# A change to a kernel

A Trainium2 kernel in raw Bass. Each change is traced through the code before it is run; then its result is given, and at the end why.

## The inputs

From the reference program:

~~~python
D_MODEL = 1024
BATCH = 1
SEQ = 1024
DEPTH = 1
N_META = 16
D_CONV = D_MODEL
CONV_WIDTH = 31
HG_HEADS = 8
HG_DK = 128
HG_DV = D_MODEL // HG_HEADS
D_HK = HG_HEADS * HG_DK
D_HV = HG_HEADS * HG_DV
CHUNK = 64
EPS = 1e-6
SPLIT_SIZES = (D_CONV, D_CONV, D_CONV, D_HK, D_HK, D_HV, D_HV, D_MODEL, D_MODEL)
D_IN = D_CONV * 3 + D_HK * 2 + D_HV * 2 + D_MODEL * 2
_first_inputs = first_inputs
_narrow_inputs = first_inputs
LEFT_CHUNKS = 8
BAND = (LEFT_CHUNKS + 1) * CHUNK
ATT_HEAD_DIM = 64
ATT_HEADS = D_MODEL // 128
ATT_WIDTH = ATT_HEADS * ATT_HEAD_DIM
REL_CLIP = 128
CONV_CH = D_MODEL // 4
CONV_K = 3
SG_WIDTH = D_MODEL // 4
SG_GROUPS = 4
SG_GROUP_DIM = SG_WIDTH // SG_GROUPS
SG_BLOCK = 128
GROUP_DIM = 64
MIX_WIDTH = ATT_WIDTH + CONV_CH + SG_WIDTH
N_GROUPS = MIX_WIDTH // GROUP_DIM
IN_WIDTH = 3 * ATT_WIDTH + 3 * CONV_CH + 2 * SG_WIDTH
D_FF = 4 * D_MODEL
_first_inputs_2 = second_inputs
_narrow_inputs_2 = second_inputs
D_MIX = D_MODEL
OFF_Q = 0
def setup_inputs(seed=0):
    out = dict(first_inputs(seed))
    for name, value in second_inputs(seed + 1).items():
        if name != "x":
            out[name + "_2"] = value
    for name, value in third_inputs(seed + 2).items():
        if name != "x":
            out[name + "_3"] = value
    return out
def setup_inputs(seed=0):
    import zlib
    import numpy as np
    out = dict(_drawn_inputs(seed))
    spreads = {}
    factors = {'rel_bias_2': 2.765}
    for name, (base, spread) in spreads.items():
        noise = np.random.default_rng([zlib.crc32(name.encode()), seed]).standard_normal(out[name].shape)
        drawn = base * np.exp(spread * noise) if base else spread * noise
        out[name] = __import__('jax').numpy.asarray(drawn.astype(out[name].dtype))
    for name, factor in factors.items():
        out[name] = (out[name] * factor).astype(out[name].dtype)
    return out
~~~

## The kernel

This version passes the check below. Parts that the changes do not touch are left out, as marked.

~~~python
from contextlib import ExitStack
import numpy as np
import concourse.bass as bass
from concourse import mybir
F = mybir.dt.float32
FR = mybir.dt.float32r
I32 = mybir.dt.int32
ACT = mybir.ActivationFunctionType
ALU = mybir.AluOpType
AX = mybir.AxisListType.X
ADD, SUB, MUL, MAX, MIN = ALU.add, ALU.subtract, ALU.mult, ALU.max, ALU.min
COPY, SQUARE, EXP, SQRT = ACT.Copy, ACT.Square, ACT.Exp, ACT.Sqrt
P = 128
D_MODEL = 1024
T = 1024
KT = 8
META = 16
TM = T + META
TAPS = 31
HIST = TAPS - 1
EPS = 1e-6
# ... lines 22 to 26 left out
BAND = 640
# ... lines 28 to 47 left out
SGU, QKV, SHORT, OUT2, MLP2 = 100, 108, 120, 126, 138
# ... lines 49 to 58 left out
def down_at(base, g, j, hf=0):
# ... lines 60 to 66 left out
POOL_ORDER = (0, 1, 2, 6, 7, 3, 4, 5)
# ... lines 68 to 72 left out
    def tick(self, *key, by=1):
        self.n += by
        assert not self.draft or key not in self.at, key
        self.at[key] = self.n
        return self.sem, by
    def __call__(self, *key):
        return self.sem, (self.at.get(key, 1) if self.draft else self.at[key])
class Transfers:
    def __init__(self, signals):
        self.signals, self.n = signals, 0
    def turn(self):
        s = self.signals[self.n % len(self.signals)]
        self.n += 1
        return s, (s.sem, s.n) if s.n else None
# ... lines 87 to 93 left out
        self.loaded, self.stored = self.loads.done, self.stores.done
        self.hi, self.lo = new("weight_hi"), new("weight_lo")
        self.gemm, self.h_used = new("product_done"), new("tile_used")
        self.h_hi, self.h_lo_v, self.h_lo_p = new("tile_hi"), new("tile_lo_dve"), new("tile_lo_pool")
        self.ev, self.ev_v = new("evacuated_act"), new("evacuated_dve")
        self.sq, self.acc_v, self.acc_p = new("squares"), new("sums_dve"), new("sums_pool")
        self.tok, self.root, self.inv = new("token_sums"), new("token_roots"), new("token_inverses")
        self.bc, self.row, self.nrm = new("rows_spread"), new("rows_kept"), new("normed")
# ... lines 102 to 107 left out
        self.gn_pe, self.gn_act, self.gn_dve = new("group_sums"), new("group_act"), new("group_dve")
        self.at_pe, self.at_act, self.at_dve = new("attention_products"), new("attention_act"), new("attention_dve")
        self.sc_dve = new("short_conv_dve")
# ... lines 111 to 114 left out
class Banks:
    def __init__(self, aps):
        self.aps, self.freed, self.n, self.at = list(aps), [None] * len(aps), 0, {}
    def take(self, key, until):
        s = self.n % len(self.aps)
        self.n += 1
        old, self.freed[s], self.at[key] = self.freed[s], until, self.aps[s]
        return self.aps[s], old
    def of(self, *key):
        return self.at[key]
    def only(self, *aps):
        self.aps, self.freed, self.n = list(aps), [None] * len(aps), 0
class Side:
    def __init__(self):
        self.jobs = []
    def turn(self, n=1):
        for _ in range(n):
            if self.jobs:
                try:
                    next(self.jobs[0])
                except StopIteration:
                    self.jobs.pop(0)
    def add(self, job):
        self.jobs.append(job)
        return job
    def finish(self, job):
        while job in self.jobs:
            self.turn()
# ... lines 143 to 145 left out
def pause(n):
    for _ in range(n):
        yield
# ... lines 149 to 154 left out
def flat(ap):
    return ap.rearrange("p a b -> p (a b)")
# ... lines 157 to 163 left out
def program(nc, A, tables, draft):
# ... lines 165 to 168 left out
    def sb(name, shape, dt=F, scope=ctx):
        return scope.enter_context(nc.sbuf_tensor(name, shape, dt))
# ... lines 171 to 173 left out
    hh = sb("hh", [P, KT, TM], FR)
    hl = sb("hl", [P, KT, TM], FR)
# ... lines 176 to 179 left out
    O = X = MX = Y = B0 = sb("B0", [P, KT, T])
    psum = ctx.enter_context(nc.psum_tensor("psum", [P, 8, 512], F))
# ... lines 182 to 202 left out
    with ExitStack() as s:
        Cb = sb("Cb", [P, KT, T], F, s)
        av = sb("av", [P, 2, HIST + T], F, s)
# ... lines 206 to 211 left out
    with ExitStack() as s:
        qa = sb("qa", [P, 2, T], F, s)
        ka = sb("ka", [P, 2, T], F, s)
        va = sb("va", [P, 2, T], F, s)
        oa = sb("oa", [P, 8, 128], F, s)
        bias = sb("bias", [P, 2, BAND], F, s)
# ... lines 218 to 225 stand in the diff
        sgw = sb("sgw", [P, 4, 128], F, s)
        sgc = sb("sgc", [P, 3, 256], F, s)
# ... lines 228 to 239 left out
    with ExitStack() as s:
# ... lines 241 to 245 left out
        row = sb("row", [4, 2, T], F, s)
# ... lines 247 to 270 left out
    def V(name, i=0, n=1):
        return vec[:, VECS[name][0] + i:VECS[name][0] + i + n]
# ... lines 273 to 275 left out
    ident, ones = C("ident"), C("ones")
    selA8 = C("selA8").rearrange("p (h m) -> p h m", h=8)
    selB8 = C("selB8", 8).rearrange("p (h m) -> p h m", h=8)
# ... lines 279 to 291 stand in the diff
    def spent(i):
        return c.gemm(i, 1 if i in DOWN else 0)
    def free_tile(ver, k):
        last = POOL_ORDER[-1] if ver == "cat" else KT - 1
# ... lines 296 to 298 left out
    def side_of(ap, hf):
        return ap[:, hf * 512:(hf + 1) * 512]
    def on_pool(ver, k):
        return k in GP_TILES and (ver, k) != ("mix", 5)
    def gn_sq(k):
# ... lines 304 to 313 stand in the diff
    def up_buf(tmp6, u):
# ... lines 315 to 328 left out
    def xr_of(m, *hf):
        if not hf:
            return av[:, m % 2, 0:T]
        n = m - 4 + 4 * hf[0]
        return av[:, n // 2 % 2, n % 2 * 512:n % 2 * 512 + 512]
    def square_of(m):
# ... lines 335 to 342 stand in the diff
    CAT_ORDER = (0, 1, 2, 6, 7, 5, 3, 4)
    POOLS = (3, 2, 1, 0)
    def mixed(k):
        return c.at_act("mx", k) if k < 4 else c.gn_dve("y", k - 4, 1)
    def tensor():
        pe = nc.tensor
        side = Side()
        def grab(ring, key, until):
            x, old = ring.take(key, until)
            if old:
                pe.wait_ge(*old)
            return x
        split_in = set()
        def three(pr, hd, i, k, kw, first, final, xh, xl, off, halves=(0, 1)):
            s = i % 2
            if (i, kw // 4) not in split_in:
                split_in.add((i, kw // 4))
                pe.wait_ge(*c.lo(i, kw // 4))
            a, b = wh[:, s, kw * 128:(kw + 1) * 128], wl[:, s, kw * 128:(kw + 1) * 128]
            if hd is not None:
                parts = [(pr[:, j, 0:REST], HEAD + j * REST, REST) for j in range(2)]
                lead = [(hd[:, 0:HEAD], 0, HEAD)]
                groups = [parts, lead] if first else [parts + lead]
            else:
                groups = [[(pr[:, j, :], off + j * 512, 512) for j in halves]]
            for g in groups:
                for n, (w, x) in enumerate(((a, xh), (b, xh), (a, xl))):
                    for out, c0, width in g:
                        ins = pe.matmul(out, w, x[:, k, c0:c0 + width], start=first and n == 0, stop=final and n == 2)
            return ins
        def gemm(i, until, lead=None, ready=None, last=False, order=tuple(range(KT))):
            pr = grab(pairs, (i, 0), until)
            hd = grab(head, (i,), lead) if lead else None
            for n, k in enumerate(order):
                if ready:
                    pe.wait_ge(*low_done(ready, k))
                ins = three(pr, hd, i, k, k, n == 0, n == KT - 1, hh, hl, META)
                if last and n < KT - 1:
                    ins.then_inc(*c.h_used.tick(i, k))
                if n < KT - 1:
                    side.turn()
            ins.then_inc(*c.gemm.tick(i, 0))
            side.turn()
        def gemm_half(i, hf, until, ver=None):
            pr = grab(pairs, (i, 0), until)
            for k in range(KT):
                if ver:
                    pe.wait_ge(*low_done(ver, k, hf))
                ins = three(pr, None, i, k, k, k == 0, k == KT - 1, hh, hl, META, (hf,))
                if k < KT - 1:
# ... lines 393 to 398 stand in the diff
                k = order[n]
                if n == 0:
                    prs[e] = grab(pairs, (i + e, 0), untils[e])
# ... lines 402 to 417 left out
        def spread(st, slot, meta=False):
# ... lines 419 to 524 left out
        job = None
# ... lines 526 to 564 left out
        job = None
# ... lines 566 to 615 left out
        for hf in range(2):
# ... lines 617 to 620 left out
        def group_norm(ks):
# ... lines 622 to 632 left out
            for k in ks:
                for g in range(2):
                    x = grab(aux, ("gb", k, g), c.gn_dve("y", k, g))
                    pe.wait_ge(*c.gn_dve("r", ks[0], g))
                    pe.matmul(x, selB4[:, k, :], R[:, g * 512:(g + 1) * 512],
                              start=True, stop=True).then_inc(*c.gn_pe.tick("row", k, g))
                yield
        def spatial():
# ... lines 641 to 650 left out
            for m in range(2):
                for g in range(2):
                    x = grab(aux, ("mix", m, g), c.sp_dve("add", m, g))
                    pe.wait_ge(*c.sp_dve("b", 7))
                    for b_ in range(4):
                        for n in range(2):
                            ins = pe.matmul(x[64 * n:64 * n + 64, b_ * 128:(b_ + 1) * 128],
                                            vg[:, 4 * g + b_, (2 * m + n) * 64:(2 * m + n + 1) * 64],
                                            sgw[:, 2 * m + n, :], start=True, stop=True)
                    ins.then_inc(*c.sp_pe.tick("mix", m, g))
                    yield
# ... lines 662 to 726 stand in the diff
            for n in range(4):
                until = c.ev("sv", n, hf) if n < 2 else c.ev("su", n - 2, hf)
                gemm_half(SGU + 4 * hf + n, hf, until, "nx2" if n == 0 else None)
            if hf == 0:
# ... lines 731 to 754 stand in the diff
        duo(OUT2, "mix", [c.ev_v("x2", 0), c.ev_v("x2", 1)], order=MIX_ORDER)
# ... lines 756 to 770 left out
        for hf in range(2):
# ... lines 772 to 816 left out
        for hf in range(2):
            last_downs(MLP2, hf, hdh, hdl)
            side.add(rest_square("n6", hf))
        for hf in range(2):
# ... lines 821 to 900 left out
        job = None
# ... lines 902 to 948 left out
        for hf in range(2):
# ... lines 950 to 976 left out
    def scalar():
        se = nc.scalar
        side = Side()
        done = [0]
        def split(n):
            while done[0] <= min(n, NSLAB - 1):
                i = done[0]
                done[0] += 1
                s = i % 2
                se.wait_ge(*c.weight_in[s](i))
                if i >= 2:
                    se.wait_ge(*spent(i - 2))
                se.activation(wh[:, s, :], raw[:, s, :], COPY).then_inc(*c.hi.tick(i))
        def slab(i):
            split(i + 1)
            side.turn(KT)
# ... lines 993 to 1010 left out
        def roots(st, slot, func, meta=False, **kw):
# ... lines 1012 to 1118 left out
        job = None
# ... lines 1120 to 1204 left out
        job = None
# ... lines 1206 to 1275 left out
        def squares_out(m, *hf):
            se.wait_ge(*c.ev_v("out", m, *hf))
            for n, (st, scale) in enumerate((("o1", 1.0), ("o2", V("final_g", m)))):
                dst, x = out_square(m, n), X[:, m, :]
                if m > 3:
                    se.wait_ge(*(c.acc_v(st, 4, *hf) if m == 7 else c.acc_v(st, m - 3)))
                    dst, x = side_of(dst, *hf), side_of(x, *hf)
                se.activation(dst, x, SQUARE, scale=scale).then_inc(*c.sq.tick(st, m, *hf))
        def roots_out(hf):
            ra, rb = (rr[:, z, 4 * hf:4 * hf + 4] for z in range(2))
            se.wait_ge(*c.tok("o", hf))
            se.activation(ra, aux.of("tok", "o", hf)[:, 0:4], SQRT, scale=1.0 / 1024,
                          bias=EPS).then_inc(*c.root.tick("o1", hf))
# ... lines 1289 to 1314 left out
        def group_norm(ks, ready, slot_free, rows_free):
            for n, k in enumerate(ks):
                se.wait_ge(*ready[n])
                se.wait_ge(*slot_free[n])
                se.activation(gn_sq(k), MX[:, 4 + k, :], SQUARE).then_inc(*c.gn_act.tick("sq", k))
                yield
            se.wait_ge(*c.gn_pe("sum", ks[-1]))
            if rows_free:
                se.wait_ge(*rows_free)
            for g in range(2):
                se.activation(group_rows(ks)[:, g * 512:(g + 1) * 512], aux.of("gs", ks[0], g)[0:8, :], SQRT,
                              scale=1.0 / 64, bias=EPS).then_inc(*c.gn_act.tick("root", ks[0], g))
            yield from pause(5 + len(ks))
        def spatial():
            for g in range(2):
                yield from pause(2 if g == 0 else 5)
                for m in range(2):
                    se.wait_ge(*c.sp_pe("t", m, g))
                    se.activation(vg[:, 4 * g:4 * g + 4, 128 * m:128 * (m + 1)], chunks(aux.of("sv", m, g), 4),
                                  COPY).then_inc(*c.sp_act.tick("t", m, g))
# ... lines 1335 to 1337 left out
            se.activation(bag[:, :, 1:2], bag[:, :, 1:2], SQRT, scale=1.0, bias=EPS).then_inc(*c.sp_act.tick("sd"))
            yield
            yield from pause(8 + 8 + 4)
            yield from group_norm([2, 3], [c.sp_dve("mul", 0, 1), c.sp_dve("mul", 1, 1)],
# ... lines 1342 to 1382 stand in the diff
            x = pairs.of(i, 0)[:, hf, :]
            if n < 2:
                se.activation(vg[:, 4 * hf:4 * hf + 4, 128 * m:128 * (m + 1)], chunks(x, 4),
                              ACT.Gelu).then_inc(*c.ev.tick("sv", m, hf))
            else:
                se.wait_ge(*c.stored("xs", 6 + m, hf))
                se.activation(side_of(MX[:, 6 + m, :], hf), x, ACT.Gelu).then_inc(*c.ev.tick("su", m, hf))
# ... lines 1390 to 1395 left out
        job = side.add(spatial())
        for n in range(4):
            slab(SGU + 4 + n)
            gates_in(n, 1)
        for j in range(4):
# ... lines 1401 to 1441 stand in the diff
        high("mix", 7, MX[:, 7, :], mixed(7))
        duo(OUT2)
        side.drain()
        def square(st, m, ready, *hf):
            se.wait_ge(*ready)
            dst, x = square_5(st, m), X[:, m, :]
# ... lines 1448 to 1451 left out
            if hf:
                dst, x = side_of(dst, *hf), side_of(x, *hf)
            se.activation(dst, x, SQUARE).then_inc(*c.sq.tick(st, m, *hf))
        def half_mean_root(st, hf):
            se.wait_ge(*c.tok(st, hf))
            se.activation(rr[:, 0, 4 * hf:4 * hf + 4], aux.of("tok", st, hf)[:, 0:4], SQRT, scale=1.0 / 1024,
                          bias=EPS).then_inc(*c.root.tick(st, hf))
        def mlp_high(k, hf):
            half_high("ff2", k, hf, half_slot(xn, k), c.nrm("ff2", k, hf))
        def relu_half(base, tmp6, u, hf):
            se.wait_ge(*c.gemm(base + 4 * hf + u, 0))
            if 4 * hf + u > 5:
                se.wait_ge(*c.ml_dve("lo", base, u - 2, 0))
            se.activation(up_half(tmp6, u, hf), pairs.of(base + 4 * hf + u, 0)[:, hf, :],
                          ACT.Relu).then_inc(*c.ev.tick("up", base, u, hf))
        def first_ups(base, tmp6, xh, high):
            def up_high(u, hf):
                se.wait_ge(*c.ml_dve("sq", base, u, hf))
# ... lines 1470 to 1530 left out
        for hf, tiles in ((0, ((), (), (), ())), (1, ((), (0, 1), (2, 3, 4), (5, 6)))):
# ... lines 1532 to 1624 left out
        job = side.add(mlstm(0))
# ... lines 1626 to 1752 left out
    def vector():
        ve = nc.vector
        side = Side()
# ... lines 1756 to 1766 left out
        def inverse(st, slot, meta=False):
# ... lines 1768 to 1797 left out
        ve.tensor_tensor(lbv[:, 0, :], lbv[:, 1, :], lbv[:, 2, :], ADD).then_inc(*c.small.tick("sum"))
# ... lines 1799 to 1847 left out
                        ve.tensor_tensor(dst, src, m, MUL).then_inc(*c.hg_dve.tick("A", h, lv, g))
# ... lines 1849 to 1903 left out
        job = None
# ... lines 1905 to 1942 left out
            def add(k):
                ve.wait_ge(*c.sq("cs", k))
                if k > 1:
                    ve.wait_ge(*c.acc_v("cs", k - 1))
                ve.tensor_tensor(accc[:, :], accc[:, :], tmp[:, (23 + k) % 3, :], ADD).then_inc(*c.acc_v.tick("cs", k))
# ... lines 1948 to 1979 left out
        job = None
# ... lines 1981 to 2124 left out
                    ve.scalar_tensor_tensor(y, y, V("gg2", 4 + k), aux.of("gb", k, g), MUL,
                                            MUL).then_inc(*c.gn_dve.tick("y", k, g))
                yield
        def spatial():
# ... lines 2129 to 2137 left out
            ve.reciprocal(bag[:, :, 1:2], bag[:, :, 1:2]).then_inc(*c.sp_dve.tick("inv"))
            yield
            ve.wait_ge(*c.sp_dve("inv"))
            ve.wait_ge(*c.loaded("sgc"))
            for i in range(8):
# ... lines 2143 to 2145 left out
                ve.tensor_tensor(vg[:, i, :], vg[:, i, :], sgc[:, 0, :], MUL).then_inc(*c.sp_dve.tick("g", i))
                ve.wait_ge(*c.sp_dve("g", i))
                ve.tensor_tensor(vg[:, i, :], vg[:, i, :], sgc[:, 1, :], ADD).then_inc(*c.sp_dve.tick("b", i))
                yield
            yield from pause(8)
            for m in range(2):
                for g in range(2):
# ... lines 2153 to 2156 left out
                    ve.tensor_tensor(chunks(u, 4), chunks(aux.of("mix", m, g), 4),
                                     sgc[:, 2:3, m * 128:(m + 1) * 128].to_broadcast([P, 4, 128]),
                                     ADD).then_inc(*c.sp_dve.tick("add", m, g))
                    ve.wait_ge(*c.ev("su", m, g))
                    ve.wait_ge(*c.sp_dve("add", m, g))
# ... lines 2162 to 2211 stand in the diff
                         C("tri").rearrange("p (o t) -> p o t", o=1).to_broadcast([P, 4, 128]),
                         MUL).then_inc(*c.sp_dve.tick("ws"))
        ve.memset(zb[:, 0:2], 0.0).then_inc(*c.sp_dve.tick("pad"))
# ... lines 2215 to 2221 stand in the diff
            yield from group_norm([m])
        for m in range(2):
# ... lines 2224 to 2232 stand in the diff
            for n in (1, 2):
                ve.wait_ge(*c.sc_dve("tap", m, n - 1))
                key = ("tap", m, 1) if n == 1 else ("c", m)
# ... lines 2236 to 2242 stand in the diff
                    low("mix", k, MX[:, k, :])
            ve.wait_ge(*c.ev("bg", m))
            ve.wait_ge(*c.sc_dve("c", m))
            ve.tensor_tensor(y, y, gt[:, 0, :], MUL).then_inc(*c.sc_dve.tick("y", m))
# ... lines 2247 to 2252 left out
        def mixed_in(m, *hf):
            i, x, b = OUT2 + m + (4 * hf[0] if hf else 0), X[:, m, :], xb_of(m)
            ve.wait_ge(*c.gemm(i, 0))
            ve.wait_ge(*c.loaded("xb", m))
# ... lines 2257 to 2260 left out
        def add_mean_square(st, m, *hf):
            acc, y = acc5[:, :], square_5(st, m)
            ve.wait_ge(*c.sq(st, m, *hf))
# ... lines 2264 to 2311 left out
            ve.tensor_tensor(q, q, q, MUL).then_inc(*c.ml_dve.tick("sq", base, u, *hf))
            ve.wait_ge(*c.ml_act("hi", base, u, *hf))
            ve.tensor_tensor(xl, q, fp(xh), SUB).then_inc(*c.ml_dve.tick("lo", base, u, *hf))
# ... lines 2315 to 2344 left out
        for hf, tiles in ((0, {}), (1, {2: (0, 1), 3: (2,), 4: (3, 4), 5: (5,), 6: (6, 7)})):
# ... lines 2346 to 2399 left out
            ve.tensor_scalar(i_, i_, -1.0, None, MUL).then_inc(*c.gt_dve.tick("nm"))
# ... lines 2401 to 2507 left out
        job = None
# ... lines 2509 to 2531 left out
                ve.tensor_tensor(q[:, w:], src[:, w:], src[:, 0:T - w], ADD).then_inc(*c.pl_dve.tick("sum", g, t))
# ... lines 2533 to 2678 left out
            ve.tensor_tensor(x, x, aux.of("row", "m2", hf), SUB).then_inc(*c.nrm.tick("m2", k, hf))
# ... lines 2680 to 2753 left out
        side = Side()
        done = [0]
        def split(n):
            while done[0] <= min(n, NSLAB - 1):
                i = done[0]
                done[0] += 1
                s = i % 2
                gp.wait_ge(*c.hi(i))
                for p in range(2):
                    a = slice(p * 512, (p + 1) * 512)
                    gp.tensor_tensor(wl[:, s, a], raw[:, s, a], fp(wh[:, s, a]), SUB).then_inc(*c.lo.tick(i, p))
        def slab(i):
            split(i + 1)
            side.turn(KT)
# ... lines 2768 to 2822 left out
        job = None
# ... lines 2824 to 2840 left out
        job = None
# ... lines 2842 to 2917 left out
    def sync():
        sp = nc.sync
        side = Side()
# ... lines 2921 to 2928 left out
        def load(key, out, in_):
            s, before = c.loads.turn()
            if before:
                sp.wait_ge(*before)
            sp.dma_start(out, in_).then_inc(*s.tick(*key, by=16))
# ... lines 2934 to 2938 left out
        def slab(i, last=False):
            fetch(i + 2)
            side.turn(KT - 1)
            if last:
                fetch(i + 3)
            side.turn()
# ... lines 2945 to 2989 left out
        def branch(base, name, source, freed):
            load((name, 0), av[:, 0, 0:T], source(0))
            duo(base)
            for m in range(8):
                if m < 7:
                    sp.wait_ge(*freed(m - 1))
# ... lines 2996 to 3014 left out
        for n, (m, hf) in enumerate(tiles):
# ... lines 3016 to 3021 left out
        def keep(*ks):
# ... lines 3023 to 3037 stand in the diff
        load(("sgw",), flat(sgw[:, :, :]), A["sgw"])
        load(("sgc",), flat(sgc[:, :, :]), A["sgc"])
        fetch(SGU + 7)
        keep_half(6, 1)
        keep_half(7, 1)
# ... lines 3043 to 3055 stand in the diff
        sp.wait_ge(*c.stored("xs", 0))
        load(("xb", 0), xs0[:, :], XS[0])
# ... lines 3058 to 3081 left out
        for hf in range(2):
# ... lines 3083 to 3194 left out
    bias = I["rel_bias_2"][0][:, rel]
# ... lines 3196 to 3212 left out
_INS = ("xin", "wts", "vec", "cst", "masks", "bias", "sgw", "sgc", "w_pool")
# ... lines 3214 to 3221 left out
        A = {n: nc.dram_tensor("in_" + n, arrays["in_" + n].shape, F, kind="ExternalInput").ap() for n in _INS}
# ... lines 3223 to 3227 left out
~~~

## The check

Each version is built for the chip and then run in the instruction-level simulator with its race detector on. The run must end, and the outputs must be finite and agree with the reference within bounds. A version can fail by a data race, a semaphore race, a deadlock, NaN or inf, wrong values, a read of memory that it has not written, or a refusal by the build. The simulator fills memory that was never written with NaN and refuses most reads of bytes that still belong to an earlier tile. The race detector takes semaphore waits and drains, with what follows from them, as order. Queue order serves between TensorE's matmuls and transposes, except in the row-tile case below; on another engine it does not order a compute instruction's write after an earlier compute instruction's read, whatever the distance. It also counts as data races, when nothing orders them, two engines on one PSUM bank and 32-partition quadrant, reads included; two matmuls from different row tiles of one tiling mode into one bank and quadrant; and two Pool instructions in which different Q7 cores both read or both write the same 16 partitions, the cores being counted from each operand's start partition. A wait on an engine's compute instruction covers its earlier compute instructions. Most reads of SBUF or PSUM bytes last written under another tensor's name are refused, padding included.

## Change 1, to the kernel above

~~~diff
--- before.py
+++ after.py
@@ -218,8 +218,8 @@
         pp = sb("pp", [P, 3, BAND], F, s)
         pt = sb("pt", [P, 2, BAND], F, s)
         st2 = sb("st2", [P, 4, 8], F, s)
-        ss2 = sb("ss2", [P, 8], F, s)
-        rsum = sb("rsum", [P, 2, 8], F, s)
+        ss2 = sb("ss2", [P, 16], F, s)
+        rsum = sb("rsum", [P, 16], F, s)
         zb = sb("zb", [P, T + 2], F, s)
         gt = sb("gt", [P, 2, T], F, s)
         vg = sb("vg", [P, 8, 256], F, s)
@@ -279,13 +279,15 @@
     selA4 = C("selA4").rearrange("p (t m) -> p t m", t=4)
     selB4 = C("selB4", 8).rearrange("p (t m) -> p t m", t=4)
     pairs = Banks([psum[:, 0:2, :], psum[:, 2:4, :]])
+    lanes = Banks([psum[:, 2, :], psum[:, 3, :]])
     head = Banks([psum[:, 4, :]])
     aux = Banks([psum[:, 5, :], psum[:, 6, :], psum[:, 7, :]])
-    S, TL, PT, OUT = psum[:, 4:6, :], psum[:, 5, 128:256], psum[:, 6, :], psum[:, 7, :]
+    S = [flat(psum[:, 4 * hd:4 * hd + 2, :]) for hd in range(2)]
+    OUT = S[1][:, 640:768]
+    PT = [flat(psum[:, 6:8, :])[:, 0:640], flat(psum[:, 6:8, :])[:, 640:1024], S[0][:, 640:896]]
     LB, OML = lbv[:, 1, :], lbv[:, 2, :]
     i_, f_, a_, u_, w_ = row[:, 0, :], row[:, 1, :], pb[0:4, 0, :], pb[0:4, 1, :], h3[0:4, :]
     shf = kd3[0:4, :]
-    osq = vg[:, :, 0:64]
     decay = work[:, 4, :]
     def lev(lv):
         return work[:, lv % 4, 0:T]
@@ -304,10 +306,12 @@
         return gt[:, 0 if k == 2 else 1, :]
     def group_rows(ks):
         return zb[0:8, 2:] if 2 in ks else qa[0:8, 0, :]
-    def pp_slot(j, n):
-        return pp[:, (16 * j + n) % 3, :]
-    def pt_slot(j, n):
-        return pt[:, (16 * j + n) % 2, :]
+    def pp_slot(n, hd):
+        z = 2 * (n % 2) + hd
+        return pp[:, z, :] if z < 3 else flat(vg[:, :, :])[:, 0:BAND]
+    def pt_slot(n, hd):
+        a = BAND * (1 + hd)
+        return flat(vg[:, :, :])[:, a:a + BAND] if n % 2 else pt[:, hd, :]
     def gate_buf(m):
         return (sg[:, 1, 0:T], sg[:, 1, 0:T], sg[:, 1, 0:T], sg[:, 1, 0:T], av[:, 0, 0:T], av[:, 1, 0:T],
                 sg[:, 1, 0:T], av[:, 0, 0:T])[m]
@@ -335,8 +339,10 @@
         return t7[:, (0, 0, 1, 3, 4, 5, 0, 1)[m], :] if m else acc7[:, :]
     sums = t7[:, 2, :]
     def keys(i):
-        n = min(BAND, 128 * (i % 8 + 1))
-        return n, 128 * (i % 8 + 1) - n
+        n = min(BAND, 128 * (i + 1))
+        return n, 128 * (i + 1) - n
+    def turned(n, hd):
+        return min(384, keys(n)[0]) if hd else keys(n)[0]
     taps = flat(psum[:, 6:8, :])
     KEEP_X = (6, 7, 4, 5, 0, 1, 2, 3)
     MIX_ORDER = (0, 1, 2, 3, 4, 6, 7, 5)
@@ -393,6 +399,15 @@
                     side.turn()
             ins.then_inc(*c.gemm.tick(i, 0))
             side.turn()
+        def gemm_halves(i, untils):
+            for hf in range(2):
+                grab(lanes, (i, hf), untils[hf])
+                for k in range(KT):
+                    ins = three(psum[:, 2:4, :], None, i, k, k, k == 0, k == KT - 1, hh, hl, META, (hf,))
+                    if k < KT - 1:
+                        side.turn()
+                ins.then_inc(*(c.gemm.tick(i, 0) if hf else c.gemm.tick(i, "left")))
+                side.turn()
         def duo(i, ver, untils, lead=None, order=tuple(range(KT))):
             prs, hds = [None, None], [None, None]
             for e, n in duo_steps():
@@ -662,65 +677,66 @@
             yield from group_norm([2, 3])
         def attention(j):
             s = j % 2
-            sp = flat(S)
-            if j:
-                pe.wait_ge(*c.at_act("mx", j - 1))
             pe.wait_ge(*c.ev("av", j))
             for n in range(8):
-                ins = pe.transpose(sp[:, n * 128:(n + 1) * 128], va[:, s, n * 128:(n + 1) * 128], ident)
+                ins = pe.transpose(S[1][:, n * 128:(n + 1) * 128], va[:, s, n * 128:(n + 1) * 128], ident)
             ins.then_inc(*c.at_pe.tick("vT", j))
             yield
-            for n in range(18):
-                if n < 16:
-                    hd, i = n // 8, n % 8
+            for n in range(10):
+                if n < 8:
                     nk, k0 = keys(n)
-                    lo = 64 * hd
                     if n == 0:
                         pe.wait_ge(*c.at_act("vT", j))
+                        if j:
+                            pe.wait_ge(*c.at_act("mx", j - 1))
                     else:
-                        pe.wait_ge(*c.at_dve("max", j, n - 1))
-                    if nk > 512 and n >= 2 and keys(n - 2)[0] > 512:
-                        pe.wait_ge(*c.at_act("tail", j, n - 2))
-                    for a0 in range(0, nk, 512):
-                        wd = min(512, nk - a0)
-                        ins = pe.matmul(sp[:, a0:a0 + wd], qa[lo:lo + 64, s, i * 128:(i + 1) * 128],
-                                        ka[lo:lo + 64, s, k0 + a0:k0 + a0 + wd], start=True, stop=True)
+                        pe.wait_ge(*(c.at_dve("o", j, n - 3) if n > 2 else c.at_dve("max", j, n - 1, 1)))
+                    for a0 in range(0, nk, 256):
+                        wd = min(256, nk - a0)
+                        for hd in range(2):
+                            lo = 64 * hd
+                            ins = pe.matmul(S[hd][:, a0:a0 + wd], qa[lo:lo + 64, s, n * 128:(n + 1) * 128],
+                                            ka[lo:lo + 64, s, k0 + a0:k0 + a0 + wd], start=True, stop=True)
                     ins.then_inc(*c.at_pe.tick("qk", j, n))
-                if n >= 2:
-                    m = n - 2
-                    hd, i = m // 8, m % 8
-                    nk = min(BAND, 128 * (i + 1))
-                    kt = i + 1 - nk // 128
-                    pe.wait_ge(*c.at_act("pT", j, m))
-                    if m == 0 and j:
-                        pe.wait_ge(*c.at_dve("o", j - 1, 1))
-                    if m == 8:
-                        pe.wait_ge(*c.at_dve("o", j, 0))
-                    for b_ in range(nk // 128):
-                        a0 = (kt + b_) * 128 + 64 * hd
-                        ins = pe.matmul(OUT[:, 64 * i:64 * i + 64], pt_slot(j, m)[:, b_ * 128:(b_ + 1) * 128],
-                                        va[:, s, a0:a0 + 64], start=(b_ == 0), stop=(b_ == nk // 128 - 1))
-                    ins.then_inc(*c.at_pe.tick("pv", j, m))
-                if 1 <= n < 17:
+                yield
+                if 1 <= n < 9:
                     m = n - 1
-                    nk = min(BAND, 128 * (m % 8 + 1))
-                    p = pp_slot(j, m)
-                    pe.wait_ge(*c.at_act("exp", j, m))
-                    if nk > 512:
-                        pe.transpose(TL, p[:, 512:640], ident).then_inc(*c.at_pe.tick("tail", j, m))
+                    nk = keys(m)[0]
                     if m:
-                        pe.wait_ge(*c.at_act("pT", j, m - 1))
-                    elif j:
-                        pe.wait_ge(*c.at_act("pT", j - 1, 15))
-                    for b_ in range(min(512, nk) // 128):
-                        ins = pe.transpose(PT[:, b_ * 128:(b_ + 1) * 128], p[:, b_ * 128:(b_ + 1) * 128], ident)
+                        pe.wait_ge(*c.at_act("pT", j, m - 1, 1))
+                    for hd in range(2):
+                        pe.wait_ge(*c.at_act("exp", j, m, hd))
+                        for b_ in range(nk // 128):
+                            x, z = (PT[2], b_ - 3) if hd and b_ > 2 else (PT[hd], b_)
+                            if hd and b_ == 3 and n < 8:
+                                pe.wait_ge(*c.at_dve("max", j, n, 0))
+                            ins = pe.transpose(x[:, z * 128:(z + 1) * 128],
+                                               pp_slot(m, hd)[:, b_ * 128:(b_ + 1) * 128], ident)
                     ins.then_inc(*c.at_pe.tick("pT", j, m))
                 yield
-            yield
-            yield
-            pe.wait_ge(*c.at_dve("tn", j, 1))
+                for hd in range(2):
+                    if n >= 2:
+                        m = n - 2
+                        nk, k0 = keys(m)
+                        pe.wait_ge(*c.at_act("pT", j, m, hd))
+                        if hd == 0:
+                            if n < 8:
+                                pe.wait_ge(*c.at_dve("max", j, n, 1))
+                            elif m:
+                                pe.wait_ge(*c.at_dve("o", j, m - 1))
+                        elif nk > 384:
+                            pe.wait_ge(*c.at_dve("pT", j, m))
+                        for b_ in range(nk // 128):
+                            a0 = k0 + b_ * 128 + 64 * hd
+                            ins = pe.matmul(OUT[:, 64 * hd:64 * hd + 64], pt_slot(m, hd)[:, b_ * 128:(b_ + 1) * 128],
+                                            va[:, s, a0:a0 + 64], start=(b_ == 0), stop=(b_ == nk // 128 - 1))
+                        if hd:
+                            ins.then_inc(*c.at_pe.tick("pv", j, m))
+                    yield
+            yield from pause(4)
+            pe.wait_ge(*c.at_dve("tn", j))
             for i in range(8):
-                ins = pe.transpose(sp[:, i * 128:(i + 1) * 128], oa[:, i, :], ident)
+                ins = pe.transpose(S[0][:, i * 128:(i + 1) * 128], oa[:, i, :], ident)
             ins.then_inc(*c.at_pe.tick("mx", j))
         job = None
         for hf in range(2):
@@ -731,24 +747,34 @@
                 side.drain()
                 job = side.add(spatial())
         for j in range(4):
-            gemm(QKV + 3 * j, c.ev("aq", j))
-            gemm(QKV + 3 * j + 1, c.ev("ak", j))
-            gemm(QKV + 3 * j + 2, c.ev("av", j))
+            for n, name in enumerate(("aq", "ak", "av")):
+                if j:
+                    gemm_halves(QKV + 3 * j + n, [c.ev(name, j, 0), c.ev(name, j)])
+                else:
+                    gemm(QKV + n, c.ev(name, 0))
             side.finish(job)
             if j == 0:
                 for point in aux.freed:
                     pe.wait_ge(*point)
+                lanes.freed = [c.ev("ak", 0), c.ev("ak", 0)]
+                assert pairs.n % 2 == 1
             job = side.add(attention(j))
         def tile_norm(m):
             pe.wait_ge(*c.at_act("mx", 3))
             yield from group_norm([m])
         for m in range(2):
             i = SHORT + 3 * m
-            gemm(i, c.ev("cg", m))
-            gemm(i + 1, c.ev_v("xh", m))
-            gemm(i + 2, c.ev("bg", m), last=(m == 1))
+            gemm_halves(i, [c.ev("cg", m, 0), c.ev("cg", m)])
             if m == 0:
+                gemm_halves(i + 1, [c.ev_v("xh", m, 0), c.ev_v("xh", m)])
+                gemm_halves(i + 2, [c.ev("bg", m, 0), c.ev("bg", m)])
+                side.finish(job)
                 side.add(tile_norm(0))
+            else:
+                pairs.only(psum[:, 0:2, :], psum[:, 2:4, :])
+                pairs.freed = [c.at_act("mx", 3), c.ev("cg", 1)]
+                gemm(i + 1, c.ev_v("xh", m))
+                gemm(i + 2, c.ev("bg", m), last=True)
         side.drain()
         side.add(pause(1))
         side.add(tile_norm(1))
@@ -1342,41 +1368,39 @@
                                   [c.sp_dve("mul", 1, 0), c.sp_dve("mul", 1, 1)], None)
         def attention(j):
             s = j % 2
-            sp = flat(S)
             se.wait_ge(*c.at_pe("vT", j))
-            se.activation(va[:, s, :], sp, COPY).then_inc(*c.at_act.tick("vT", j))
-            yield
-            for n in range(18):
-                if 1 <= n < 17:
-                    m = n - 1
-                    nk, _ = keys(m)
-                    q = pt_slot(j, m)
-                    if m >= 2:
-                        se.wait_ge(*c.at_pe("pv", j, m - 2))
-                    elif j:
-                        se.wait_ge(*c.at_pe("pv", j - 1, 14 + m))
-                    if nk > 512:
-                        se.wait_ge(*c.at_pe("tail", j, m))
-                        se.activation(q[:, 512:640], TL, COPY).then_inc(*c.at_act.tick("tail", j, m))
-                    se.wait_ge(*c.at_pe("pT", j, m))
-                    w3 = min(512, nk)
-                    se.activation(q[:, 0:w3], PT[:, 0:w3], COPY).then_inc(*c.at_act.tick("pT", j, m))
-                if n < 16:
-                    nk, _ = keys(n)
-                    p = pp_slot(j, n)
-                    se.wait_ge(*c.at_dve("nm", j, n))
-                    se.activation(p[:, 0:nk], p[:, 0:nk], EXP, bias=st2[:, n % 4, 1:2],
-                                  accum_out=rsum[:, n // 8, n % 8:n % 8 + 1]).then_inc(*c.at_act.tick("exp", j, n))
-                if n in (9, 17):
-                    hd = n // 16
-                    se.wait_ge(*c.at_dve("ss", j, hd))
-                    se.activation(ss2[:, :], ss2[:, :], SQRT, scale=1.0 / 64, bias=EPS).then_inc(*c.at_act.tick("ss", j, hd))
+            se.activation(va[:, s, :], S[1], COPY).then_inc(*c.at_act.tick("vT", j))
+            yield
+            for n in range(10):
                 yield
-            yield
-            yield
+                for hd in range(2):
+                    if n < 8:
+                        p = pp_slot(n, hd)[:, 0:keys(n)[0]]
+                        se.wait_ge(*c.at_dve("nm", j, n, hd))
+                        se.activation(p, p, EXP, bias=st2[:, 2 * (n % 2) + hd, 1:2],
+                                      accum_out=rsum[:, 2 * n + hd:2 * n + hd + 1]).then_inc(*c.at_act.tick("exp", j, n, hd))
+                    yield
+                if 1 <= n < 9:
+                    se.wait_ge(*c.at_pe("pT", j, n - 1))
+                    for hd in range(2):
+                        w = turned(n - 1, hd)
+                        se.activation(pt_slot(n - 1, hd)[:, 0:w], PT[hd][:, 0:w],
+                                      COPY).then_inc(*c.at_act.tick("pT", j, n - 1, hd))
+                yield
+            se.wait_ge(*c.at_dve("s", j))
+            se.activation(ss2[:, :], ss2[:, :], SQRT, scale=1.0 / 64).then_inc(*c.at_act.tick("ss", j))
+            yield from pause(4)
             se.wait_ge(*c.at_pe("mx", j))
             se.wait_ge(*c.stored("xs", j))
-            se.activation(MX[:, j, :], sp, COPY, scale=V("gg2", j)).then_inc(*c.at_act.tick("mx", j))
+            se.activation(MX[:, j, :], S[0], COPY, scale=V("gg2", j)).then_inc(*c.at_act.tick("mx", j))
+        def slab_halves(i, evict):
+            split(i + 1)
+            side.turn(9)
+            se.wait_ge(*c.gemm(i, "left"))
+            evict(0)
+            side.turn(7)
+            se.wait_ge(*c.gemm(i, 0))
+            evict(1)
         def gates_in(n, hf):
             i, m = SGU + 4 * hf + n, n % 2
             se.wait_ge(*c.gemm(i, 0))
@@ -1401,41 +1425,50 @@
             s = j % 2
             for n, (name, dst, scale) in enumerate((("aq", qa, 0.125), ("ak", ka, 1.0), ("av", va, 1.0))):
                 i = QKV + 3 * j + n
-                slab(i)
-                se.wait_ge(*c.gemm(i, 0))
-                if j >= 2 and n == 0:
-                    se.wait_ge(*c.at_pe("pv", j - 2, 15))
-                se.activation(dst[:, s, :], flat(pairs.of(i, 0)), COPY, scale=scale).then_inc(*c.ev.tick(name, j))
+                def evict(hf):
+                    if j >= 2 and n == 0 and hf == 0:
+                        se.wait_ge(*c.at_pe("pv", j - 2, 7))
+                    se.activation(side_of(dst[:, s, :], hf), lanes.of(i, hf), COPY,
+                                  scale=scale).then_inc(*(c.ev.tick(name, j) if hf else c.ev.tick(name, j, 0)))
+                if j:
+                    slab_halves(i, evict)
+                else:
+                    slab(i)
+                    se.wait_ge(*c.gemm(i, 0))
+                    se.activation(dst[:, s, :], flat(pairs.of(i, 0)), COPY, scale=scale).then_inc(*c.ev.tick(name, j))
             side.finish(job)
             job = side.add(attention(j))
         def tile_norm(m):
             yield from group_norm([m], [c.sc_dve("y", m)], [c.gn_pe("sum", 3 if m == 0 else 0)],
-                                  c.at_pe("pv", 2, 15) if m == 0 else c.gn_pe("row", 0, 1))
+                                  c.at_pe("pv", 2, 7) if m == 0 else c.gn_pe("row", 0, 1))
             if m == 1:
                 high("mix", 5, MX[:, 5, :], mixed(5))
         for m in range(2):
             i = SHORT + 3 * m
-            slab(i)
-            se.wait_ge(*c.gemm(i, 0))
+            def evict_cg(hf):
+                if hf == 0:
+                    se.wait_ge(*(c.sc_dve("c", 0) if m else c.gn_pe("row", 3, 1)))
+                se.activation(zb[:, 2 + 512 * hf:514 + 512 * hf], lanes.of(i, hf),
+                              COPY).then_inc(*(c.ev.tick("cg", m) if hf else c.ev.tick("cg", m, 0)))
+            def evict_bg(hf):
+                if hf == 0:
+                    se.wait_ge(*c.gn_pe("sum", 2))
+                se.activation(side_of(gt[:, 0, :], hf), lanes.of(i + 2, hf),
+                              COPY).then_inc(*(c.ev.tick("bg", 0) if hf else c.ev.tick("bg", 0, 0)))
+            slab_halves(i, evict_cg)
             if m == 0:
-                se.wait_ge(*c.gn_pe("row", 3, 1))
+                split(i + 2)
+                side.turn(16)
+                slab_halves(i + 2, evict_bg)
+                side.finish(job)
+                side.add(tile_norm(0))
             else:
-                se.wait_ge(*c.sc_dve("c", 0))
-            se.activation(zb[:, 2:], flat(pairs.of(i, 0)), COPY).then_inc(*c.ev.tick("cg", m))
-            slab(i + 1)
-            if m == 0:
-                slab(i + 2)
-            else:
+                slab(i + 1)
                 side.drain()
                 last_slab(i + 2, "mix", {k: (MX[:, k, :], mixed(k)) for k in (0, 1, 2, 3, 4, 6)})
-            se.wait_ge(*c.gemm(i + 2, 0))
-            if m == 0:
-                se.wait_ge(*c.gn_pe("sum", 2))
-            else:
+                se.wait_ge(*c.gemm(i + 2, 0))
                 se.wait_ge(*c.sc_dve("y", 0))
-            se.activation(gt[:, 0, :], flat(pairs.of(i + 2, 0)), COPY).then_inc(*c.ev.tick("bg", m))
-            if m == 0:
-                side.add(tile_norm(0))
+                se.activation(gt[:, 0, :], flat(pairs.of(i + 2, 0)), COPY).then_inc(*c.ev.tick("bg", m))
         split(OUT2 + 1)
         side.add(tile_norm(1))
         side.turn()
@@ -2162,50 +2195,56 @@
                     ve.tensor_tensor(y, y, u, MUL).then_inc(*c.sp_dve.tick("mul", m, g))
                     yield
             yield from group_norm([2, 3])
-        def wide(ap):
-            return ap.rearrange("p (t o) -> p t o", o=1).to_broadcast([P, 8, 64])
+        def heads_of(ap):
+            return ap.rearrange("p t (h d) -> p (t h) d", h=2)
         def attention(j):
-            sp = flat(S)
-            yield
-            for n in range(18):
-                m = n - 2
-                if n < 16:
-                    nk, _ = keys(n)
-                    hd = n // 8
-                    mx, nm = (st2[:, n % 4, z:z + 1] for z in range(2))
-                    if n % 8 == 0:
-                        ve.wait_ge(*c.loaded("bias", 2 * j + hd))
-                    if n >= 3:
-                        ve.wait_ge(*c.at_pe("pT", j, n - 3))
-                    elif j:
-                        ve.wait_ge(*c.at_pe("pT", j - 1, 13 + n))
-                    ve.wait_ge(*c.at_pe("qk", j, n))
-                    if nk > 512 and n and keys(n - 1)[0] > 512:
-                        ve.wait_ge(*c.at_act("tail", j, n - 1))
-                    ve.tensor_tensor_reduce(pp_slot(j, n)[:, 0:nk], sp[:, 0:nk], bias[:, hd, BAND - nk:BAND], 1.0,
-                                            -3.0e38, ADD, MAX, mx).then_inc(*c.at_dve.tick("max", j, n))
-                    ve.wait_ge(*c.at_dve("max", j, n))
-                    ve.tensor_scalar(nm, mx, -1.0, None, MUL).then_inc(*c.at_dve.tick("nm", j, n))
-                if m in (7, 15):
-                    hd = m // 8
-                    oh = oa[:, :, 64 * hd:64 * hd + 64]
-                    ve.wait_ge(*c.at_act("exp", j, m))
-                    ve.reciprocal(rsum[:, hd, :], rsum[:, hd, :]).then_inc(*c.at_dve.tick("r", j, hd))
+            yield
+            for n in range(10):
+                if n < 8:
+                    nk = keys(n)[0]
+                    for hd in range(2):
+                        slot = 2 * (n % 2) + hd
+                        mx, nm = (st2[:, slot, z:z + 1] for z in range(2))
+                        if n == 0:
+                            ve.wait_ge(*c.loaded("bias", 2 * j + hd))
+                        if n >= 2:
+                            ve.wait_ge(*c.at_pe("pT", j, n - 2))
+                        elif j:
+                            ve.wait_ge(*c.at_pe("pT", j - 1, 6 + n))
+                        ve.wait_ge(*c.at_pe("qk", j, n))
+                        ve.tensor_tensor_reduce(pp_slot(n, hd)[:, 0:nk], S[hd][:, 0:nk], bias[:, hd, BAND - nk:BAND],
+                                                1.0, -3.0e38, ADD, MAX, mx).then_inc(*c.at_dve.tick("max", j, n, hd))
+                        ve.wait_ge(*c.at_dve("max", j, n, hd))
+                        ve.tensor_scalar(nm, mx, -1.0, None, MUL).then_inc(*c.at_dve.tick("nm", j, n, hd))
+                yield
+                if 1 <= n < 9 and keys(n - 1)[0] > 384:
+                    nk = keys(n - 1)[0]
+                    ve.wait_ge(*c.at_pe("pT", j, n - 1))
+                    ve.tensor_copy(pt_slot(n - 1, 1)[:, 384:nk], PT[2][:, 0:nk - 384]).then_inc(*c.at_dve.tick("pT", j, n - 1))
+                yield
+                yield
+                if n >= 2:
+                    m = n - 2
                     ve.wait_ge(*c.at_pe("pv", j, m))
-                    if j and hd == 0:
+                    if j and m == 0:
                         ve.wait_ge(*c.at_pe("mx", j - 1))
-                    ve.wait_ge(*c.at_dve("r", j, hd))
-                    ve.tensor_tensor(oh, OUT.rearrange("p (t c) -> p t c", t=8), wide(rsum[:, hd, :]),
-                                     MUL).then_inc(*c.at_dve.tick("o", j, hd))
-                    ve.wait_ge(*c.at_dve("o", j, hd))
-                    ve.tensor_tensor(osq, oh, oh, MUL).then_inc(*c.at_dve.tick("sq", j, hd))
-                    ve.wait_ge(*c.at_dve("sq", j, hd))
-                    ve.tensor_reduce(ss2[:, :], osq, AX, ADD).then_inc(*c.at_dve.tick("ss", j, hd))
-                    ve.wait_ge(*c.at_act("ss", j, hd))
-                    ve.reciprocal(ss2[:, :], ss2[:, :]).then_inc(*c.at_dve.tick("ri", j, hd))
-                    ve.wait_ge(*c.at_dve("ri", j, hd))
-                    ve.tensor_tensor(oh, oh, wide(ss2[:, :]), MUL).then_inc(*c.at_dve.tick("tn", j, hd))
+                    ve.tensor_copy(oa[:, m, :], OUT).then_inc(*c.at_dve.tick("o", j, m))
+                    ve.wait_ge(*c.at_dve("o", j, m))
+                    for hd in range(2):
+                        x, z = oa[:, m, 64 * hd:64 * hd + 64], 2 * m + hd
+                        ve.tensor_tensor_reduce(flat(vg[:, :, :])[:, 1920 + 64 * hd:1984 + 64 * hd], x, x, 1.0, 0.0, MUL,
+                                                ADD, ss2[:, z:z + 1]).then_inc(*c.at_dve.tick("ss", j, z))
                 yield
+            ve.wait_ge(*c.at_act("exp", j, 7, 1))
+            ve.tensor_tensor(rsum[:, :], rsum[:, :], rsum[:, :], MUL).then_inc(*c.at_dve.tick("r", j))
+            ve.wait_ge(*c.at_dve("r", j))
+            ve.scalar_tensor_tensor(ss2[:, :], rsum[:, :], 64.0 * EPS, ss2[:, :], MUL, ADD).then_inc(*c.at_dve.tick("s", j))
+            ve.wait_ge(*c.at_act("ss", j))
+            ve.reciprocal(ss2[:, :], ss2[:, :]).then_inc(*c.at_dve.tick("ri", j))
+            ve.wait_ge(*c.at_dve("ri", j))
+            ve.tensor_tensor(heads_of(oa[:, :, :]), heads_of(oa[:, :, :]),
+                             ss2[:, :].rearrange("p (t o) -> p t o", o=1).to_broadcast([P, 16, 64]),
+                             MUL).then_inc(*c.at_dve.tick("tn", j))
             yield
         ve.wait_ge(*c.loaded("sgw"))
         ve.tensor_tensor(sgw[:, :, :], sgw[:, :, :],
@@ -2215,7 +2254,7 @@
         job = side.add(spatial())
         side.turn(32)
         for j in range(4):
-            side.turn(24)
+            side.turn(48 if j else 24)
             side.finish(job)
             job = side.add(attention(j))
         def tile_norm(m):
@@ -2224,9 +2263,18 @@
             i = SHORT + 3 * m
             y = MX[:, 4 + m, :]
             side.turn(16)
-            ve.wait_ge(*c.gemm(i + 1, 0))
             ve.wait_ge(*c.ev("cg", m))
-            ve.tensor_tensor(zb[:, 2:], zb[:, 2:], flat(pairs.of(i + 1, 0)), MUL).then_inc(*c.ev_v.tick("xh", m))
+            if m == 0:
+                for hf in range(2):
+                    side.turn(7 if hf else 9)
+                    z = zb[:, 2 + 512 * hf:514 + 512 * hf]
+                    ve.wait_ge(*(c.gemm(i + 1, 0) if hf else c.gemm(i + 1, "left")))
+                    ve.tensor_tensor(z, z, lanes.of(i + 1, hf),
+                                     MUL).then_inc(*(c.ev_v.tick("xh", 0) if hf else c.ev_v.tick("xh", 0, 0)))
+            else:
+                side.turn(8)
+                ve.wait_ge(*c.gemm(i + 1, 0))
+                ve.tensor_tensor(zb[:, 2:], zb[:, 2:], flat(pairs.of(i + 1, 0)), MUL).then_inc(*c.ev_v.tick("xh", m))
             ve.wait_ge(*c.ev_v("xh", m))
             ve.wait_ge(*c.stored("xs", 4 + m))
             ve.tensor_scalar(y, zb[:, 0:T], V("cw2", m), None, MUL).then_inc(*c.sc_dve.tick("tap", m, 0))
@@ -2236,7 +2284,8 @@
                 ve.scalar_tensor_tensor(y, zb[:, n:n + T], V("cw2", 2 * n + m), y, MUL,
                                         ADD).then_inc(*c.sc_dve.tick(*key))
             if m == 0:
-                side.turn(8)
+                side.turn(16)
+                side.finish(job)
             else:
                 side.drain()
                 for k in (0, 1, 2, 4):
@@ -3023,15 +3072,11 @@
             for k in ks:
                 sp.wait_ge(*c.nrm("x1", k, 1))
                 store(("xs", k), XS[k], X[:, k, :])
-        def attention(j):
-            yield
-            for n in range(18):
-                if n in (0, 8):
-                    if j:
-                        sp.wait_ge(*c.at_dve("max", j - 1, n + 7))
-                    load(("bias", 2 * j + n // 8), bias[:, n // 8, :], A["bias"][2 * j + n // 8])
-                yield
-            yield
+        def biases(j):
+            for hd in range(2):
+                if j:
+                    sp.wait_ge(*c.at_dve("max", j - 1, 7, hd))
+                load(("bias", 2 * j + hd), bias[:, hd, :], A["bias"][2 * j + hd])
         fetch(SGU + 3)
         keep_half(6, 0)
         keep_half(7, 0)
@@ -3043,13 +3088,11 @@
         for n, ks in enumerate((KEEP_X[2:4], KEEP_X[4:6], KEEP_X[6:8])):
             fetch(QKV + n)
             keep(*ks)
-        job = None
         for j in range(4):
-            for n in range(3):
-                slab(QKV + 3 * j + n)
-            if job:
-                side.finish(job)
-            job = side.add(attention(j))
+            slab(QKV + 3 * j)
+            slab(QKV + 3 * j + 1)
+            biases(j)
+            slab(QKV + 3 * j + 2)
         for i in range(SHORT, SHORT + 6):
             slab(i, last=(i == SHORT + 5))
         side.drain()
~~~

### Trace

1. Hunks in the diff's order.
- `ss2` becomes [P,16] and `rsum` [P,16]. `lanes` is a ring over banks 2 and 3. S[0] is banks 0-1 and S[1] banks 4-5. OUT is bank 5, columns 128-255. PT[0] is bank 6 plus bank 7 columns 0-127, PT[1] the rest of bank 7, and PT[2] bank 1, columns 128-383.
- `pp_slot` and `pt_slot` take (n, hd) and borrow `vg`. `keys` loses its modulo, and `turned` is new.
- `gemm_halves` ticks "left" and then 0.
- PE `attention` has ten rounds with both heads in each. The QKV and SHORT loops use `lanes` once j > 0.
- ACT `attention`, `slab_halves`, and the evictions per half.
- DVE `attention` has per-head maxima, a DVE copy out of PT[2], an `o` copy per block, and norms at the end.
- Sync `biases` replaces a side job.

2. Sizes and slots. `vg` is 8*256 = 2048 wide. For odd n, pp (hd 1) uses 0:640, pt uses 640:1280 and 1280:1920, and the square scratch uses 1920:2048. They are disjoint and end exactly at 2048. `pp` indices stay below 3. `ss2` grows by 32 bytes per partition and `rsum` not at all. Nothing overflows.

3. Hand-over of banks at j = 0. The assert makes `pairs.n` odd after the three gemms, so "av" sat in banks 0-1 and "ak" in banks 2-3. `lanes.freed` holds ev("ak", 0), and attention(0) begins with `pe.wait_ge(*c.ev("av", j))`, which releases S[0]. Banks 5-7 are released by the loop over `aux.freed`.

4. qk matmuls. hd 0 uses rows 0-63 into banks 0-1, and hd 1 uses rows 64-127 into banks 4-5. Different row tiles therefore never share a bank. With pieces of 256, nk = 640 gives 0, 256 and 512, and none crosses column 512.

5. Does qk(n) overwrite S while DVE still reads it? For n = 1, 2 it waits on max(n-1, 1). For n > 2 it waits on o(n-3). DVE round r issues max(r,0), nm, max(r,1), nm, then the copy pT(r-1), then o(r-2). So o(n-3) is in round n-1, and the wait covers max(n-1,1), the copy pT(n-2) and the OUT read of n-3. At n = 5 qk(5) writes bank 1 columns 0-127, and o(2) covers the DVE copy of block 3 from that bank. All accesses of S are ordered here.

6. OUT in bank 5. In middle round n = 5, pv(3) waits `c.at_dve("max", j, n, 1)`, the last DVE read of S[1] for n = 5, and this also covers o(2). At n = 8 and 9 it waits on o(m-1). DVE reads OUT only after pv(m). Bank 5 is clean.

7. PT[0] and PT[1]. The transposes of block m wait `c.at_act("pT", j, m - 1, 1)`, which covers both ACT reads of banks 6-7. ACT reads again only after at_pe pT(m). These two are ordered.

8. PT[2] shares bank 1 with S[0] and has a DVE reader:
`ve.tensor_copy(pt_slot(n - 1, 1)[:, 384:nk], PT[2][:, 0:nk - 384])`
Its writer is the PE transpose with hd = 1 and b_ > 2, guarded only by
`if hd and b_ == 3 and n < 8: pe.wait_ge(*c.at_dve("max", j, n, 0))`.
What keeps the transposes of block m from meeting the DVE copy of block m-1?
- n = 4, m = 3: nk = 512, so b_ = 3 writes PT[2]. The wait is max(4,0). No copy came before it in this j.
- n = 5, m = 4: the wait is max(5,0), in DVE round 5. The copy of block 3 is in DVE round 4, which is earlier, so it is covered.
- n = 7, m = 6: max(7,0) covers the copy of block 5 from round 6.
- n = 8, m = 7: `n < 8` is false, so there is no such wait. The copy of block 6 is issued in DVE round 7, after nm(7,1).

9. Does another wait at n = 8 cover that copy? PE issues no qk(8), so no wait on o(5) comes first. The waits before the block-7 transposes are at_act pT(6,1), exp(7,0) and exp(7,1). ACT's pT(6,1) waits on at_pe pT(6) only. exp(7,1) waits on nm(7,1), which precedes the copy in DVE order, so it says nothing about the copy.
In PE round 7, pv(5) waited on max(7,1) and on at_dve pT(5). Both come before the copy of block 6.
The first PE waits that cover at_dve pT(6) are those of pv(6): o(5) for hd 0, then pT(6) for hd 1. They stand after the transposes in round 8.

10. Could an interleaved gemm carry the order? `gemm_halves` waits on ACT evictions and on Pool `lo`. Pool waits on ACT `hi`, and ACT's split waits on weight loads and earlier gemms. Sync's `biases` waits on max(j-1, 7, hd), again before the copy. None of the printed waits reaches at_dve pT(6).

11. The pair is therefore DVE reading bank 1, columns 128-383 (block 6, nk = 640, 256 columns) against PE writing the same columns for block 7. keys(6) and keys(7) both give 640, so both instructions exist in every j. The Trainium skill's PSUM page asks for semaphore order by bank and quadrant between TensorE writes and VectorE reads; here neither the bytes nor the bank are ordered.

12. Could a hang come first? For n = 4 to 7, PE pT(n-1) needs max(n,0). That needs qk(n) and pT(n-2), both issued earlier on PE. pv(n-2) needs the copy from DVE round n-1, whose input pT(n-2) is already issued. ACT runs 9 segments before it waits on "left", and PE runs 7 before that tick. ACT's ninth segment, pT(0), needs PE's seventh, which is issued before the tick. No cycle appears.

13. SBUF reuse. ACT writes pt_slot(m) after at_pe pT(m), which follows pv(m-2) on PE. DVE writes pp_slot(n) after at_pe pT(n-2). At the start of the next j, pT(j-1, 6+n) serves. `oa` is rewritten after at_pe mx(j-1). `rsum` for j+1 is written after nm(j+1,0), later on DVE than its reads. These hold.

14. Arithmetic. Unnormalised o divided by sqrt((sum o^2 + 64*EPS*r^2)/64) equals the normalised form, with r the row sum. `rsum` and `ss2` both index 2*m + hd. The values would be right if the order held.

15. Weighing. The single fault found is the last PT[2] refill at n = 8, missing an order on the DVE copy of block 6. It is absent by semaphores on every schedule and first arises in attention(0). The forecast is a data race in PSUM bank 1.

Verdict before the run: it fails with a data race (chance of passing: 6 in 100).

### Result

The version failed with a data race.

~~~text
PsumBankConflict: PSUM bank conflict (core 0): PE WRITE(psum) and the earlier DVE READ(psum) both use PSUM bank 1, partitions 0-31, and nothing orders them: the earlier instruction is DVE instruction #927 and engine PE is only synchronized with DVE instructions through #926.
Prior Instruction I-23638 : DVE TensorCopy wait:S[attention_products]>=21 out=[dt.float32@pt_set+1024:[[1280, 128], [1, 256]]] in=[dt.float32@psum_set+640:[[4096, 128], [1, 256]]]  update:S[attention_dve]++1
Current Instruction I-7747 :  PE Matmult out=[dt.float32@psum_set+640:[[4096, 128], [1, 128]]] in=[dt.float32@cst_set:[[2160, 128], [1, 128]], dt.float32@vg_set+384:[[2048, 128], [1, 128]]] start_tensor_calc=True stop_tensor_calc=True is_transpose=True tile_size=(128, 128) tile_position=(0, 0) 
~~~

## Trying a fix

Steps 8 to 11 found this fault. DVE #927 writes `pt` at 640 + 384 = 1024, the block 6 copy; PE I-7747 reads `vg` at 384, tile 3 of block 7. The n = 8 refill needs `at_dve` pT(j, 6) before bank 1 is written.

~~~diff
--- before.py
+++ after.py
@@ -709,6 +709,6 @@
                         for b_ in range(nk // 128):
                             x, z = (PT[2], b_ - 3) if hd and b_ > 2 else (PT[hd], b_)
-                            if hd and b_ == 3 and n < 8:
-                                pe.wait_ge(*c.at_dve("max", j, n, 0))
+                            if hd and b_ == 3:
+                                pe.wait_ge(*(c.at_dve("max", j, n, 0) if n < 8 else c.at_dve("pT", j, m - 1)))
                             ins = pe.transpose(x[:, z * 128:(z + 1) * 128],
                                                pp_slot(m, hd)[:, b_ * 128:(b_ + 1) * 128], ident)
~~~

At n = 8 the first refill of PT[2] now waits for the copy of block 6, so bank 1 is ordered in every j. The copy needs only at_pe pT(6) and DVE round 7, whose inputs PE issued earlier, so no cycle appears. No space or count changes. The remaining risk is a fault after attention(0), in the half gemms or the SHORT hand-over, which the first stop hid. Chance of passing: 83 in 100.

The patched version passed the check.

The run confirms the order on bank 1 and shows that neither the later heads nor the SHORT hand-over, which the forecast feared, hid a second fault in the check; the patched version was not run on a chip. The patch cures the fault. It gives up the overlap of block 7's pieces 3 and 4 for head 1 with the DVE copy of block 6. No other printed refill of `PT[2]` lacks its guard.

## Why change 1 failed

The deciding rule is in the message and on the Trainium skill's PSUM page: a TensorE write and a VectorE read of one bank and quadrant need an order. Before the change, ACT emptied the tail region in its own order ahead of the next `exp`, so PE's wait on `exp` covered that read. The change moved the read to DVE, where `exp` covers nothing of it. By that page an actual overlap on a chip raises `PSUM_COLLISION` and mostly corrupts the read.

The trace in hindsight. Steps 8 and 9 decided it, and both hold: at n = 8 the guard is off, and the earliest PE waits that cover the copy of block 6 come after the transposes. The hang count in step 12 also holds: ACT's ninth segment needs PE's seventh. The first result settles that no left-out wait orders the pair in the reported case, which step 10 could claim only for printed waits. Step 10 is incomplete where it says that `gemm_halves` waits on ACT evictions: beside attention(3), the call for `i + 2` with m = 0 waits on the DVE evictions `ev_v("xh", 0, 0)` and `ev_v("xh", 0)`. Its conclusion stands, because DVE issues the first before the copy of block 6, and PE waits on the second only after the block 7 transposes. That the race recurs in every j was not shown, since the run stopped at the first. The trace named no second fault, and the patched version's pass bears out its closures for deadlock and values.

To carry over. When a PSUM scratch region is refilled under a wait that exists only while another loop stage still runs, trace the drain rounds and find the wait that covers the previous reader there. A wait on a neighbouring instruction issued just before that reader does not cover it.
